# A change to a kernel

A Trainium2 kernel in raw Bass for eight cores. Each change is traced through the code before it is run; then its result is given, and at the end why.

## The inputs

From the reference program:

~~~python
D_MODEL = 1024
BATCH = 1
SEQ = 1024
DEPTH = 1
N_MIXERS = 2
N_CONV_LAYERS = (DEPTH + N_MIXERS - 1) // N_MIXERS
N_ATTN_LAYERS = DEPTH // N_MIXERS
CONV_KERNEL = 31
CONV_EXPAND = 2
HEAD_DIM = 128
HEADS_PER_GROUP = D_MODEL // HEAD_DIM
DILATED_GROUPS = ((128, 1), (512, 4), (2048, 16))
N_GROUPS = len(DILATED_GROUPS)
N_TOTAL_HEADS = N_GROUPS * HEADS_PER_GROUP
GROUP_WIDTH = HEADS_PER_GROUP * HEAD_DIM
QKV_WIDTH = N_GROUPS * 3 * GROUP_WIDTH
BLOCK = 128
ALIBI_MAX = 8.0
D_FF = 2816
FFN_KERNEL = 3
EPS = 1e-6
kernel_name = "hybrid_conformer_dilated_attn_convffn"
_drawn_inputs = setup_inputs
def setup_inputs(seed: int = 0) -> dict:
    key = jax.random.key(seed)
    ks = jax.random.split(key, 24)
    f32 = jnp.float32
    nrm = lambda k, shape, scale: jax.random.normal(k, shape, f32) * scale
    D, Lc, La = D_MODEL, N_CONV_LAYERS, N_ATTN_LAYERS
    return {
        "x": jax.random.normal(ks[0], (BATCH, SEQ, D), f32),
        "norm_mix": 1.0 + nrm(ks[1], (DEPTH, D), 0.02),
        "norm_ffn": 1.0 + nrm(ks[2], (DEPTH, D), 0.02),
        "cm_w_in": nrm(ks[3], (Lc, D, CONV_EXPAND * D), D ** -0.5),
        "cm_b_in": nrm(ks[4], (Lc, CONV_EXPAND * D), 0.02),
        "cm_dw": nrm(ks[5], (Lc, CONV_KERNEL, D), CONV_KERNEL ** -0.5),
        "cm_dw_b": nrm(ks[6], (Lc, D), 0.02),
        "cm_ln_g": 1.0 + nrm(ks[7], (Lc, D), 0.02),
        "cm_ln_b": nrm(ks[8], (Lc, D), 0.02),
        "cm_w_out": nrm(ks[9], (Lc, D, D), D ** -0.5),
        "cm_b_out": nrm(ks[10], (Lc, D), 0.02),
        "at_w_qkv": nrm(ks[11], (La, D, QKV_WIDTH), D ** -0.5),
        "at_q_norm": 1.0 + nrm(ks[12], (La, N_TOTAL_HEADS, HEAD_DIM), 0.02),
        "at_k_norm": 1.0 + nrm(ks[13], (La, N_TOTAL_HEADS, HEAD_DIM), 0.02),
        "at_w_out": nrm(ks[14], (La, GROUP_WIDTH, D), GROUP_WIDTH ** -0.5),
        "ff_w_up": nrm(ks[15], (DEPTH, D, 2 * D_FF), D ** -0.5),
        "ff_dw": nrm(ks[16], (DEPTH, FFN_KERNEL, 2 * D_FF), FFN_KERNEL ** -0.5),
        "ff_dw_b": nrm(ks[17], (DEPTH, 2 * D_FF), 0.02),
        "ff_w_down": nrm(ks[18], (DEPTH, D_FF, D), D_FF ** -0.5),
    }
def setup_inputs(seed=0):
    import zlib
    import numpy as np
    out = dict(_drawn_inputs(seed))
    spreads = {}
    factors = {'norm_mix': 4.163,
     'norm_ffn': 4.129,
     'cm_b_in': 4.276,
     'cm_ln_g': 4.179,
     'cm_ln_b': 5.058,
     'cm_b_out': 3.004,
     'ff_dw_b': 4.381,
     'cm_dw_b': 5.21}
    for name, (base, spread) in spreads.items():
        noise = np.random.default_rng([zlib.crc32(name.encode()), seed]).standard_normal(out[name].shape)
        drawn = base * np.exp(spread * noise) if base else spread * noise
        out[name] = __import__('jax').numpy.asarray(drawn.astype(out[name].dtype))
    for name, factor in factors.items():
        out[name] = (out[name] * factor).astype(out[name].dtype)
    return out
~~~

## The kernel

This version passes the check below.

~~~python
from contextlib import ExitStack
import concourse.bass as bass
from concourse import mybir
F32 = mybir.dt.float32
F32R = mybir.dt.float32r
ALU = mybir.AluOpType
ACT = mybir.ActivationFunctionType
P = 128
EPS = 1e-6
CORES = 8
PE_TILES = (6, 7)
SHIFTS, GROUP = 4, 32
def column_layout(KT, TAPS, NP, FFK):
    at, n = {}, 0
    for name, size in (("norm_mix", KT), ("norm_ffn", KT), ("b_in", 2 * KT), ("dw_b", KT), ("ln_g", KT), ("ln_b", KT),
                       ("b_out", KT), ("halo_mask", FFK - 1), ("dw", KT * TAPS), ("ff_dw", 2 * NP * FFK),
                       ("ff_dw_b", 2 * NP)):
        at[name] = n
        n += size
    return at, n
def conformer_ffn_core(nc, x, early_in, cols_in, diag_in, gate_in, value_in, w_in, w_out, w_up, w_down, out, TAPS, FFK):
    T, D = out.shape
    KT = D // P
    NP = w_up.shape[0]
    W = x.shape[2] * 2 // KT
    TC = T + FFK - 1
    PAD = TAPS - 1
    HALO = W - T
    assert HALO == PAD + FFK - 1 and T == P and KT == 8 and w_in.shape[0] == KT - 1
    at, NCOLS = column_layout(KT, TAPS, NP, FFK)
    EARLY = at["dw"]
    ROUNDS = -(-TAPS // SHIFTS)
    GROUPS = P // GROUP
    SPAN = TC + SHIFTS * (ROUNDS - 1)
    assert SPAN + SHIFTS - 1 == W + 1
    FIRST_TAPS = (18, 18, 18, 18, 18, 19, TAPS, TAPS)
    DVE_TILES = tuple(c for c in range(KT) if c not in PE_TILES)
    POOL_SUMS = [0]
    for taps in FIRST_TAPS:
        POOL_SUMS.append(POOL_SUMS[-1] + max(TAPS - taps - 1, 0))
    PRODUCTS_BEFORE = (0, 4, 15, 25, 35, 45, 56, 66)
    SQUARES_AFTER = (64, 73)
    SQUARED_LATE = (4, 5, 6, 7)
    COPIES_AFTER = (69, 76)
    GLU_AT = {0: {16: 1}, 1: {9: 2}, 2: {8: 3}, 3: {3: 4, 14: 5}, 4: {8: 6}, 5: {8: 7}}
    JOIN_AT, JOIN_POOL_AT = 1, 5
    RING = 6
    LOAD_COLS, LOADS, KEEP_WARM = 512, 7, 13
    RESIDUALS_FIRST = 4
    SQUARES_FOLDED = {3: (1, 2, 3), 4: (4,), 5: (5,), 6: (6,)}
    SHIFT_TILES, SHIFT_AFTER = (0, 1, 2), 5
    SHIFT_PRODUCT = 52
    SHIFTED_LATE, SHIFT_AT = 4, (4, 11)
    BIG, SMALL, UPS_FIRST = 8, 8, 4
    CH = 1
    LAG = 2
    WD = LAG + 1
    NCH = KT // CH
    SUMMED, SUMS_AFTER = (0, 4, 5), 5
    HALVES = (slice(0, KT // 2), slice(KT // 2, KT))
    B_GATE, B_A, B_STAT, B_PECONV = 0, 2, 7, (0, 2)
    B_SPREAD = 6
    B_IDLE = 5
    B_CONV = (4, 5)
    B_MEAN, B_VAR, B_RMS2 = 6, 7, 4
    B_OUT = (0, 1, 2, 3, 4, 5, 4, 5)
    B_DOWN = 6
    UP_BANKS = 6
    ctx = ExitStack()
    with ctx:
        def sb(name, shape, dt=F32):
            return ctx.enter_context(nc.sbuf_tensor(name, shape, dt))
        def sem(name):
            return ctx.enter_context(nc.semaphore(name))
        xT = sb("xT", [P, KT, W])
        sq = sb("sq", [P, KT, W])
        xg = sb("xg", [P, KT, W])
        first_tile = sb("first_tile", [P, 2, W])
        hT = sb("hT", [P, KT, W])
        uT = sb("uT", [P, KT, W + 1])
        vT = sb("vT", [P, KT, TC])
        zT = sb("zT", [P, KT, TC])
        x2T = sb("x2T", [P, KT, TC])
        std = sb("std", [P, W])
        rstd = sb("rstd", [P, W])
        sig = sb("sig", [P, 2, W])
        prods = sb("prods", [P, RING, TC])
        pool_acc = sb("pool_acc", [P, 2, TC])
        pool_sum = sb("pool_sum", [P, 2, TC])
        shifts = sb("shifts", [P, len(PE_TILES), GROUPS, SPAN])
        neg_shift = sb("neg_shift", [P, TC])
        off_sq = sb("off_sq", [P, TC])
        off_sum = sb("off_sum", [P, 2, TC])
        var = sb("var", [P, TC])
        cols = sb("cols", [P, NCOLS])
        ones = sb("ones", [P, P])
        ident = sb("ident", [P, P])
        spread = sb("spread", [P, LOAD_COLS], F32R)
        eps = sb("eps", [P, 1])
        unread = sb("unread", [P, 4])
        diag = sb("diag", [P, len(PE_TILES), ROUNDS * GROUPS * GROUP])
        counts = diag[:, 0, 0:LOAD_COLS].bitcast(mybir.dt.int32)
        big = sb("big", [P, BIG, 2, KT, P])
        small = sb("small", [P, SMALL, D])
        wd_hi = sb("wd_hi", [P, WD, D], F32R)
        wd_lo = sb("wd_lo", [P, WD, D], F32R)
        y_g = sb("y_g", [P, 2, T])
        y_v = sb("y_v", [P, 2, T])
        silu_g = sb("silu_g", [P, 2, T])
        act = sb("act", [P, 2, T])
        act_hi = sb("act_hi", [P, LAG + 1, T], F32R)
        act_lo = sb("act_lo", [P, LAG + 1, T], F32R)
        out_sb = sb("out_sb", [P, D])
        ps = ctx.enter_context(nc.psum_tensor("ps", [P, 8, 512], F32))
        def col(name, n=0):
            o = at[name] + n
            return cols[:, o:o + 1]
        def tap_col(c, j):
            return col("dw", c * TAPS + j)
        x_loaded = [sem(f"x_loaded{n}") for n in range(2)]
        cols_loaded, taps_loaded, stored = sem("cols_loaded"), sem("taps_loaded"), sem("stored")
        gate0_loaded = [sem(f"gate0_loaded{n}") for n in range(2)]
        gate1_loaded = sem("gate1_loaded")
        big_loaded = [sem(f"big_loaded{n}") for n in range(BIG)]
        small_loaded = [sem(f"small_loaded{n}") for n in range(SMALL)]
        ones_ready, ident_zero, ident_ready = sem("ones_ready"), sem("ident_zero"), sem("ident_ready")
        diag_loaded = [sem(f"diag_loaded{n}") for n in range(len(PE_TILES))]
        counts_ready, spread_ready = sem("counts_ready"), sem("spread_ready")
        x_squared = sem("x_squared")
        x_folded, rms1_summed, std1_ready, rstd1_ready, h1_ready = (
            sem("x_folded"), sem("rms1_summed"), sem("std1_ready"), sem("rstd1_ready"), sem("h1_ready"))
        xg_ready, first_scaled = sem("xg_ready"), sem("first_scaled")
        gate_done, a_done, sig_raw, sig_ready, glu_ready = (
            sem("gate_done"), sem("a_done"), sem("sig_raw"), sem("sig_ready"), sem("glu_ready"))
        dve_tap = [sem("dve_tap_even"), sem("dve_tap_odd")]
        dve_conv, dve_joined, product_ready, pool_tap, pe_conv, pe_conv_out = (
            sem("dve_conv"), sem("dve_joined"), sem("product_ready"), sem("pool_tap"), sem("pe_conv"),
            sem("pe_conv_out"))
        shift_summed, shift_ready, shifted, v_squared, off_ready, squares_ready, edge_ready, spread_out, copied, squares_folded, off_folded, late_squares, late_off = (
            sem("shift_summed"), sem("shift_ready"), sem("shifted"), sem("v_squared"),
            sem("off_ready"), sem("squares_ready"), sem("edge_ready"), sem("spread_out"), sem("copied"),
            sem("squares_folded"), sem("off_folded"), sem("late_squares"), sem("late_off"))
        off_squared, centred, var_ready, std_ready, rstd_ready, scaled, z_ready = (
            sem("off_squared"), sem("centred"), sem("var_ready"), sem("std_ready"),
            sem("rstd_ready"), sem("scaled"), sem("z_ready"))
        out_done, x2_ready, x2_squared, x2_folded, rms2_summed, std2_ready, rstd2_raw, rstd2_ready, h2_ready = (
            sem("out_done"), sem("x2_ready"), sem("x2_squared"), sem("x2_folded"), sem("rms2_summed"),
            sem("std2_ready"), sem("rstd2_raw"), sem("rstd2_ready"), sem("h2_ready"))
        x2g_ready, first_up_ready = sem("x2g_ready"), sem("first_up_ready")
        up_g, up_v, g_first, v_first, g_second, v_second, g_taps, v_taps = (
            sem("up_g"), sem("up_v"), sem("g_first"), sem("v_first"), sem("g_second"), sem("v_second"),
            sem("g_taps"), sem("v_taps"))
        silu_ready, act_ready, act_hi_ready, act_lo_ready, wd_hi_ready, wd_lo_ready, down_done = (
            sem("silu_ready"), sem("act_ready"), sem("act_hi_ready"), sem("act_lo_ready"), sem("wd_hi_ready"),
            sem("wd_lo_ready"), sem("down_done"))
        summed = [sem(f"summed{n}") for n in range(2)]
        out_ready = [sem(f"out_ready{n}") for n in range(2)]
        def conv_slot(n, e):
            return ps[:, B_CONV[n % 2], e * 256:e * 256 + TC]
        shifted_ready = {c: (pe_conv_out, n + 1) for n, c in enumerate(PE_TILES)}
        for n, c in enumerate(DVE_TILES):
            shifted_ready[c] = (shifted, 1) if c < SHIFTED_LATE else (dve_conv, n + 1)
        squared = {c: 1 for c in range(SHIFTED_LATE)}
        for n, c in enumerate(SQUARED_LATE):
            squared[c] = n + 2
        def up_tile(p, half):
            return first_tile[:, half, 0:TC] if p == 0 else ps[:, (2 * p + half) % UP_BANKS, 0:TC]
        block = ctx.enter_context(nc.Block())
        @block.sync
        def _(sp):
            def load_big(n, src):
                sp.dma_start(big[:, n % BIG].rearrange("p g k c -> p (g k c)"), src).then_inc(big_loaded[n % BIG], 16)
            def load_small(n, src):
                sp.dma_start(small[:, n % SMALL], src).then_inc(small_loaded[n % SMALL], 16)
            sp.dma_start(xT[:, HALVES[0], :].rearrange("p k w -> p (k w)"), x[0]).then_inc(x_loaded[0], 16)
            sp.dma_start(big[:, 0, 0, HALVES[0]].rearrange("p k c -> p (k c)"), gate_in[0]).then_inc(gate0_loaded[0], 16)
            sp.dma_start(xT[:, HALVES[1], :].rearrange("p k w -> p (k w)"), x[1]).then_inc(x_loaded[1], 16)
            sp.dma_start(big[:, 0, 0, HALVES[1]].rearrange("p k c -> p (k c)"), gate_in[1]).then_inc(gate0_loaded[1], 16)
            sp.dma_start(big[:, 0, 1].rearrange("p k c -> p (k c)"), value_in).then_inc(big_loaded[0], 16)
            sp.dma_start(big[:, 1, 0].rearrange("p k c -> p (k c)"), w_in[0][:, 0:D]).then_inc(gate1_loaded, 16)
            sp.dma_start(cols[:, EARLY:], cols_in).then_inc(taps_loaded, 16)
            sp.dma_start(big[:, 1, 1].rearrange("p k c -> p (k c)"), w_in[0][:, D:]).then_inc(big_loaded[1], 16)
            for c in range(2, KT):
                load_big(c, w_in[c - 1])
            sp.wait_ge(spread_ready, 1)
            for n in range(len(PE_TILES)):
                sp.dma_start(diag[:, n], diag_in[n]).then_inc(diag_loaded[n], 16)
            for m in range(KT):
                load_small(m, w_out[m])
            sp.wait_ge(pe_conv, len(PE_TILES))
            for p in range(BIG):
                sp.wait_ge(a_done, p + 1)
                load_big(KT + p, w_up[p])
                if p >= UPS_FIRST:
                    sp.wait_ge(out_done, p - UPS_FIRST + 1)
                    load_small(KT + p - UPS_FIRST, w_down[p - UPS_FIRST])
            for p in range(BIG - UPS_FIRST, SMALL):
                sp.wait_ge(out_done, p + 1)
                load_small(KT + p, w_down[p])
            for p in range(NP - SMALL):
                if p + BIG < NP:
                    sp.wait_ge(up_v, p + 1)
                    load_big(KT + BIG + p, w_up[p + BIG])
                sp.wait_ge(wd_lo_ready, p + 1)
                load_small(KT + SMALL + p, w_down[p + SMALL])
            sp.wait_ge(out_ready[0], 1)
            sp.dma_start(out[:, 0:D // 2], out_sb[:, 0:D // 2]).then_inc(stored, 16)
            sp.wait_ge(stored, 2 * 16)
        @block.gpsimd
        def _(pool):
            g = nc.gpsimd
            g.iota(counts, pattern=[[7919, LOAD_COLS]], base=-4194304, channel_multiplier=40503).then_inc(counts_ready, 1)
            g.memset(ones[:, :], 1.0 / D).then_inc(ones_ready, 1)
            g.memset(eps[:, :], EPS).then_inc(ones_ready, 1)
            g.memset(ident[:, :], 0.0).then_inc(ident_zero, 1)
            for c in PE_TILES:
                g.memset(uT[:, c, W:], 0.0).then_inc(edge_ready, 1)
            pool.wait_ge(ident_zero, 1)
            g.affine_select(out=ident[:, :], in_=ident[:, :], compare_op=ALU.not_equal, fill=1.0, base=0,
                            pattern=[[-1, P]], channel_multiplier=1).then_inc(ident_ready, 1)
            number = 0
            for c in range(KT):
                count = TAPS - FIRST_TAPS[c]
                for i in range(2, count + 1):
                    pool.wait_ge(product_ready, number + min(i + 1, count))
                    summed_so_far = POOL_SUMS[c] + (i - 2 if i == count else max(i - 3, 0))
                    if summed_so_far:
                        pool.wait_ge(pool_tap, summed_so_far)
                    acc = pool_acc[:, i % 2, :]
                    if i < count:
                        before = prods[:, (number + i - 2) % RING, :] if i < 4 else acc
                        ins = g.tensor_tensor(acc, before, prods[:, (number + i) % RING, :], ALU.add)
                    else:
                        n = DVE_TILES.index(c)
                        if n >= 2:
                            pool.wait_ge(dve_conv, n - 1)
                        dst = pool_sum[:, n % 2, :]
                        ins = g.tensor_tensor(dst, pool_acc[:, 0, :], pool_acc[:, 1, :], ALU.add)
                    ins.then_inc(pool_tap, 1)
                number += count
            pool.wait_ge(v_squared, 1)
            g.tensor_tensor(sq[:, 0:2, 0:TC], sq[:, 0:2, 0:TC], sq[:, 2:4, 0:TC], ALU.add).then_inc(squares_folded, 1)
            pool.wait_ge(squares_folded, 1)
            g.tensor_tensor(sq[:, 0, 0:TC], sq[:, 0, 0:TC], sq[:, 1, 0:TC], ALU.add).then_inc(squares_folded, 1)
            pool.wait_ge(shifted, 1)
            pool.wait_ge(*shifted_ready[4])
            g.tensor_tensor(off_sum[:, 0, :], vT[:, 3, :], vT[:, 4, :], ALU.add).then_inc(off_folded, 1)
            pool.wait_ge(h2_ready, KT)
            for p in range(NP):
                pool.wait_ge(wd_hi_ready, p + 1)
                g.tensor_tensor(wd_lo[:, p % WD, :], small[:, p % SMALL, :], wd_hi[:, p % WD, :].bitcast(F32),
                                ALU.subtract).then_inc(wd_lo_ready, 1)
        @block.scalar
        def _(a):
            s = nc.scalar
            a.dma_start(cols[:, 0:EARLY], early_in).then_inc(cols_loaded, 16)
            a.wait_ge(ones_ready, 2)
            def load_table(func, n):
                s.activation(unread[:, n:n + 1], eps[:, :], func)
            load_table(ACT.Sqrt, 0)
            a.wait_ge(x_loaded[0], 16)
            a.wait_ge(cols_loaded, 16)
            for k in range(KT):
                if k == KT // 2:
                    a.wait_ge(x_loaded[1], 16)
                s.activation(xg[:, k, :], xT[:, k, :], ACT.Copy, scale=col("norm_mix", k)).then_inc(xg_ready, 1)
            a.wait_ge(rms1_summed, 1)
            s.activation(std[:, :], ps[:, B_STAT, 0:W], ACT.Sqrt, bias=eps[:, :]).then_inc(std1_ready, 1)
            load_table(ACT.Sigmoid, 1)
            def sigmoid(c):
                if c == 0:
                    a.wait_ge(first_scaled, 1)
                    gate = first_tile[:, 0, :]
                else:
                    a.wait_ge(gate_done, c + 1)
                    gate = ps[:, B_GATE + c % 2, 0:W]
                if c >= 2:
                    a.wait_ge(glu_ready, c - 1)
                s.activation(sig[:, c % 2, :], gate, ACT.Sigmoid,
                             bias=col("b_in", KT + c)).then_inc(sig_raw, 1)
                a.wait_ge(sig_raw, c + 1)
                s.activation(sig[:, c % 2, 0:HALO], sig[:, c % 2, 0:HALO], ACT.Copy,
                             scale=col("halo_mask")).then_inc(sig_ready, 1)
            products = [(c, i) for c in range(KT) for i in range(TAPS - FIRST_TAPS[c])]
            def product(number):
                c, i = products[number]
                j = FIRST_TAPS[c] + i
                if i == 0:
                    a.wait_ge(glu_ready, c + 1)
                if number >= RING:
                    m, k = products[number - RING]
                    a.wait_ge(pool_tap, POOL_SUMS[m] + (k - 1 if k >= 2 else k + 1))
                s.activation(prods[:, number % RING, :], uT[:, c, j:j + TC], ACT.Copy,
                             scale=tap_col(c, j)).then_inc(product_ready, 1)
            def shift():
                a.wait_ge(shift_summed, 1)
                s.activation(neg_shift[:, :], ps[:, B_MEAN, 0:TC], ACT.Copy,
                             scale=-KT / len(SHIFT_TILES)).then_inc(shift_ready, 1)
            def square(first, end):
                a.wait_ge(*shifted_ready[end - 1])
                s.activation(sq[:, first:end, 0:TC], vT[:, first:end, :], ACT.Square).then_inc(v_squared, 1)
            def copy_shifts(n):
                a.wait_ge(spread_out, n + 1)
                s.activation(shifts[:, n].rearrange("p (b g) t -> p b (g t)", b=2), ps[:, B_SPREAD:B_SPREAD + 2, 0:GROUPS // 2 * SPAN],
                             ACT.Copy).then_inc(copied, 1)
            a.wait_ge(taps_loaded, 16)
            ends = PRODUCTS_BEFORE[1:] + (len(products),)
            for c in range(KT):
                sigmoid(c)
                for number in range(PRODUCTS_BEFORE[c], ends[c]):
                    product(number)
                    if number == SHIFT_PRODUCT:
                        shift()
                    if number == SQUARES_AFTER[0]:
                        square(0, SHIFTED_LATE)
                    if number == SQUARES_AFTER[1]:
                        square(SQUARED_LATE[0], SQUARED_LATE[0] + 1)
                    if number in COPIES_AFTER:
                        copy_shifts(COPIES_AFTER.index(number))
            load_table(ACT.Sqrt, 2)
            for c in SQUARED_LATE[1:]:
                square(c, c + 1)
            a.wait_ge(off_ready, 1)
            s.activation(off_sq[:, :], ps[:, B_MEAN, 0:TC], ACT.Square).then_inc(off_squared, 1)
            a.wait_ge(var_ready, 1)
            s.activation(std[:, 0:TC], var[:, :], ACT.Sqrt, bias=eps[:, :]).then_inc(std_ready, 1)
            for k in range(KT):
                a.wait_ge(scaled, k // CH + 1)
                s.activation(zT[:, k, :], vT[:, k, :], ACT.Silu, scale=col("ln_g", k),
                             bias=col("ln_b", k)).then_inc(z_ready, 1)
            load_table(ACT.Sqrt, 3)
            for m in range(KT):
                a.wait_ge(x2_ready, m + 1)
                s.activation(sq[:, m, 0:TC], x2T[:, m, :], ACT.Square).then_inc(x2_squared, 1)
                s.activation(xg[:, m, 0:TC], x2T[:, m, :], ACT.Copy, scale=col("norm_ffn", m)).then_inc(x2g_ready, 1)
            a.wait_ge(rms2_summed, 1)
            s.activation(std[:, 0:TC], ps[:, B_RMS2, 0:TC], ACT.Sqrt, bias=eps[:, :]).then_inc(std2_ready, 1)
            def split_down(p):
                a.wait_ge(small_loaded[p % SMALL], 16 * (p // SMALL + 2))
                if p >= WD:
                    a.wait_ge(down_done, p - WD + 1)
                s.activation(wd_hi[:, p % WD, :], small[:, p % SMALL, :], ACT.Copy).then_inc(wd_hi_ready, 1)
            for p in range(NP):
                split_down(p)
                for half, y, done, first in ((0, y_g, up_g, g_first), (1, y_v, up_v, v_first)):
                    f = p + half * NP
                    if p == 0:
                        a.wait_ge(first_up_ready, half + 1)
                    else:
                        a.wait_ge(done, p + 1)
                    if p >= 2:
                        a.wait_ge(act_ready, p - 1)
                    s.activation(y[:, p % 2, :], up_tile(p, half)[:, FFK - 1:], ACT.Identity,
                                 scale=col("ff_dw", (FFK - 1) * 2 * NP + f), bias=col("ff_dw_b", f)).then_inc(first, 1)
                a.wait_ge(g_taps, p + 1)
                s.activation(silu_g[:, p % 2, :], y_g[:, p % 2, :], ACT.Silu).then_inc(silu_ready, 1)
                a.wait_ge(act_ready, p + 1)
                if p > LAG:
                    a.wait_ge(down_done, p - LAG)
                s.activation(act_hi[:, p % (LAG + 1), :], act[:, p % 2, :], ACT.Copy).then_inc(act_hi_ready, 1)
            a.wait_ge(summed[1], 1)
            s.activation(out_sb[:, D // 2:], ps[:, B_DOWN + 1, :], ACT.Copy).then_inc(out_ready[1], 1)
            a.wait_ge(out_ready[1], 1)
            a.dma_start(out[:, D // 2:], out_sb[:, D // 2:]).then_inc(stored, 16)
        @block.vector
        def _(dve):
            v = nc.vector
            dve.wait_ge(counts_ready, 1)
            v.tensor_scalar(spread[:, :], counts, 0.6180339, None, ALU.mult).then_inc(spread_ready, 1)
            def square(tiles):
                v.tensor_tensor(sq[:, tiles, :], xT[:, tiles, :], xT[:, tiles, :], ALU.mult).then_inc(x_squared, 1)
            def fold(first, tiles):
                v.tensor_tensor(sq[:, first:first + tiles, :], sq[:, first:first + tiles, :],
                                sq[:, first + tiles:first + 2 * tiles, :], ALU.add).then_inc(x_folded, 1)
            dve.wait_ge(x_loaded[0], 16)
            square(HALVES[0])
            dve.wait_ge(x_squared, 1)
            fold(0, 2)
            dve.wait_ge(x_folded, 1)
            fold(0, 1)
            dve.wait_ge(x_loaded[1], 16)
            square(HALVES[1])
            dve.wait_ge(x_squared, 2)
            fold(KT // 2, 2)
            def scale_first(half, bank, done):
                dve.wait_ge(done, 1)
                v.tensor_tensor(first_tile[:, half, :], ps[:, bank, 0:W], rstd[:, :],
                                ALU.mult).then_inc(first_scaled, 1)
            def scale_x(tiles):
                v.tensor_tensor(hT[:, tiles, :], xg[:, tiles, :], rstd[:, :].unsqueeze(1).broadcast_to([P, KT // 2, W]),
                                ALU.mult).then_inc(h1_ready, 1)
            def glu(c):
                dve.wait_ge(sig_ready, c + 1)
                if c == 0:
                    dve.wait_ge(first_scaled, 2)
                    value = first_tile[:, 1, :]
                else:
                    dve.wait_ge(a_done, c + 1)
                    value = ps[:, B_A + c % 2, 0:W]
                v.scalar_tensor_tensor(out=uT[:, c, 0:W], in0=value, scalar=col("b_in", c),
                                       in1=sig[:, c % 2, :], op0=ALU.add, op1=ALU.mult).then_inc(glu_ready, 1)
            next_glu = [0]
            def glu_up_to(c):
                while next_glu[0] <= c:
                    glu(next_glu[0])
                    next_glu[0] += 1
            dve.wait_ge(std1_ready, 1)
            v.reciprocal(rstd[:, :], std[:, :]).then_inc(rstd1_ready, 1)
            dve.wait_ge(rstd1_ready, 1)
            dve.wait_ge(cols_loaded, 16)
            dve.wait_ge(xg_ready, KT // 2)
            scale_x(HALVES[0])
            scale_first(0, B_GATE, gate_done)
            dve.wait_ge(xg_ready, KT)
            scale_x(HALVES[1])
            scale_first(1, B_A, a_done)
            glu_up_to(0)
            def join(n, ends):
                c = DVE_TILES[n]
                for e in range(2):
                    dve.wait_ge(dve_tap[e], ends[e])
                other = conv_slot(n, FIRST_TAPS[c] % 2)
                v.tensor_tensor(vT[:, c, :], vT[:, c, :], other, ALU.add).then_inc(dve_joined, 1)
            def join_pool(n):
                c = DVE_TILES[n]
                dve.wait_ge(dve_joined, n + 1)
                dve.wait_ge(pool_tap, POOL_SUMS[c + 1])
                v.tensor_tensor(vT[:, c, :], vT[:, c, :], pool_sum[:, n % 2, :], ALU.add).then_inc(dve_conv, 1)
            dve.wait_ge(taps_loaded, 16)
            taps_done = [0, 0]
            for n, c in enumerate(DVE_TILES):
                glu_up_to(c)
                dve.wait_ge(glu_ready, c + 1)
                ends = tuple(taps_done)
                taps = FIRST_TAPS[c]
                for j in range(taps):
                    e = j % 2
                    if j >= 2:
                        dve.wait_ge(dve_tap[e], taps_done[e])
                    elif n >= 2:
                        dve.wait_ge(dve_joined, n - 1)
                    acc, src, w = conv_slot(n, e), uT[:, c, j:j + TC], tap_col(c, j)
                    if j == 0:
                        ins = v.tensor_scalar(acc, src, w, col("dw_b", c), ALU.mult, ALU.add)
                    elif j == 1 and c >= SHIFTED_LATE:
                        dve.wait_ge(shift_ready, 1)
                        ins = v.scalar_tensor_tensor(out=acc, in0=src, scalar=w, in1=neg_shift[:, :], op0=ALU.mult,
                                                     op1=ALU.add)
                    elif j == 1:
                        ins = v.tensor_scalar(acc, src, w, None, ALU.mult)
                    else:
                        dst = vT[:, c, :] if j == taps - 1 else acc
                        ins = v.scalar_tensor_tensor(out=dst, in0=src, scalar=w, in1=acc, op0=ALU.mult, op1=ALU.add)
                    ins.then_inc(dve_tap[e], 1)
                    taps_done[e] += 1
                    if n and j == JOIN_AT:
                        join(n - 1, ends)
                    if n and j == JOIN_POOL_AT:
                        join_pool(n - 1)
                    if (c, j) == SHIFT_AT:
                        dve.wait_ge(shift_ready, 1)
                        dve.wait_ge(dve_conv, n)
                        v_n = vT[:, 0:SHIFTED_LATE, :]
                        v.tensor_tensor(v_n, v_n, neg_shift[:, :].unsqueeze(1).broadcast_to([P, SHIFTED_LATE, TC]),
                                        ALU.add).then_inc(shifted, 1)
                    if j in GLU_AT.get(c, {}):
                        glu_up_to(GLU_AT[c][j])
            join(n, taps_done)
            join_pool(n)
            assert next_glu[0] == KT
            def pe_out(n):
                c = PE_TILES[n]
                dve.wait_ge(pe_conv, n + 1)
                v.scalar_tensor_tensor(out=vT[:, c, :], in0=ps[:, B_PECONV[n], 0:TC], scalar=col("dw_b", c),
                                       in1=neg_shift[:, :], op0=ALU.add, op1=ALU.add).then_inc(pe_conv_out, 1)
            pe_out(0)
            dve.wait_ge(dve_conv, len(DVE_TILES))
            dve.wait_ge(pe_conv_out, 1)
            v.tensor_tensor(off_sum[:, 1, :], vT[:, 5, :], vT[:, 6, :], ALU.add).then_inc(late_off, 1)
            for n, c in enumerate((5, 6)):
                dve.wait_ge(v_squared, squared[c])
                if n:
                    dve.wait_ge(late_squares, n)
                v.tensor_tensor(sq[:, 4, 0:TC], sq[:, 4, 0:TC], sq[:, c, 0:TC], ALU.add).then_inc(late_squares, 1)
            pe_out(1)
            def over_tiles(ap, width=TC):
                return ap.unsqueeze(1).broadcast_to([P, CH, width])
            dve.wait_ge(squares_ready, 1)
            dve.wait_ge(off_squared, 1)
            v.tensor_tensor(var[:, :], ps[:, B_VAR, 0:TC], off_sq[:, :], ALU.subtract).then_inc(var_ready, 1)
            for n in range(NCH):
                v_n = vT[:, n * CH:(n + 1) * CH, :]
                v.tensor_tensor(v_n, v_n, over_tiles(ps[:, B_MEAN, 0:TC]), ALU.subtract).then_inc(centred, 1)
                if n == 0:
                    dve.wait_ge(std_ready, 1)
                    v.reciprocal(rstd[:, 0:TC], std[:, 0:TC]).then_inc(rstd_ready, 1)
                    dve.wait_ge(rstd_ready, 1)
                dve.wait_ge(centred, n + 1)
                v.tensor_tensor(v_n, v_n, over_tiles(rstd[:, 0:TC]), ALU.mult).then_inc(scaled, 1)
            for m in range(KT):
                dve.wait_ge(out_done, m + 1)
                v.scalar_tensor_tensor(out=x2T[:, m, :], in0=ps[:, B_OUT[m], 0:TC], scalar=col("b_out", m),
                                       in1=xT[:, m, PAD:], op0=ALU.add, op1=ALU.add).then_inc(x2_ready, 1)
                for k in SQUARES_FOLDED.get(m, ()):
                    dve.wait_ge(x2_squared, k + 1)
                    if k > 1:
                        dve.wait_ge(x2_folded, k - 1)
                    v.tensor_tensor(sq[:, 0, 0:TC], sq[:, 0, 0:TC], sq[:, k, 0:TC], ALU.add).then_inc(x2_folded, 1)
            dve.wait_ge(std2_ready, 1)
            dve.wait_ge(scaled, NCH)
            v.reciprocal(rstd[:, 0:TC], std[:, 0:TC]).then_inc(rstd2_raw, 1)
            o = at["halo_mask"]
            dve.wait_ge(rstd2_raw, 1)
            v.tensor_tensor(rstd[:, 0:FFK - 1], rstd[:, 0:FFK - 1], cols[:, o:o + FFK - 1], ALU.mult).then_inc(rstd2_ready, 1)
            dve.wait_ge(rstd2_ready, 1)
            dve.wait_ge(x2_ready, KT)
            for k in range(KT):
                v.scalar_tensor_tensor(out=hT[:, k, 0:TC], in0=x2T[:, k, :], scalar=col("norm_ffn", k),
                                       in1=rstd[:, 0:TC], op0=ALU.mult, op1=ALU.mult).then_inc(h2_ready, 1)
            for half, done in ((0, up_g), (1, up_v)):
                dve.wait_ge(done, 1)
                v.tensor_tensor(up_tile(0, half), ps[:, half, 0:TC], rstd[:, 0:TC], ALU.mult).then_inc(first_up_ready, 1)
            for p in range(NP):
                for half, y, first, second, taps in ((0, y_g, g_first, g_second, g_taps),
                                                     (1, y_v, v_first, v_second, v_taps)):
                    f, up = p + half * NP, up_tile(p, half)
                    y_p = y[:, p % 2, :]
                    dve.wait_ge(first, p + 1)
                    v.scalar_tensor_tensor(out=y_p, in0=up[:, 1:1 + T], scalar=col("ff_dw", 2 * NP + f), in1=y_p,
                                           op0=ALU.mult, op1=ALU.add).then_inc(second, 1)
                    dve.wait_ge(second, p + 1)
                    v.scalar_tensor_tensor(out=y_p, in0=up[:, 0:T], scalar=col("ff_dw", f), in1=y_p,
                                           op0=ALU.mult, op1=ALU.add).then_inc(taps, 1)
                dve.wait_ge(silu_ready, p + 1)
                dve.wait_ge(v_taps, p + 1)
                if p >= 2:
                    dve.wait_ge(act_lo_ready, p - 1)
                v.tensor_tensor(act[:, p % 2, :], silu_g[:, p % 2, :], y_v[:, p % 2, :], ALU.mult).then_inc(act_ready, 1)
                dve.wait_ge(act_hi_ready, p + 1)
                v.tensor_tensor(act_lo[:, p % (LAG + 1), :], act[:, p % 2, :], act_hi[:, p % (LAG + 1), :].bitcast(F32),
                                ALU.subtract).then_inc(act_lo_ready, 1)
            dve.wait_ge(summed[0], 1)
            v.tensor_copy(out_sb[:, 0:D // 2], ps[:, B_DOWN, :]).then_inc(out_ready[0], 1)
        @block.tensor
        def _(pe):
            mm = nc.tensor.matmul
            def keep_busy(times):
                for n in range(times):
                    mm(ps[:, B_IDLE, 0:LOAD_COLS], spread[:, 0:P], spread[:, :], start=True, stop=True)
            pe.wait_ge(spread_ready, 1)
            keep_busy(LOADS)
            def rms1():
                pe.wait_ge(ones_ready, 2)
                for n, k in enumerate(SUMMED):
                    pe.wait_ge(x_folded, 3 if n else 2)
                    ins = mm(ps[:, B_STAT, 0:W], ones[:, :], sq[:, k, :], start=(n == 0), stop=(n == len(SUMMED) - 1))
                ins.then_inc(rms1_summed, 1)
            def spread_shifts(n):
                c = PE_TILES[n]
                if n == 0:
                    pe.wait_ge(ident_ready, 1)
                    pe.wait_ge(edge_ready, len(PE_TILES))
                else:
                    pe.wait_ge(copied, n)
                pe.wait_ge(glu_ready, c + 1)
                for g in range(GROUPS):
                    for s in range(SHIFTS):
                        to = slice(s * GROUP, (s + 1) * GROUP)
                        b, first = B_SPREAD + g // 2, g % 2 * SPAN
                        ins = mm(ps[to, b, first:first + SPAN], ident[:, g * GROUP:(g + 1) * GROUP], uT[:, c, s:s + SPAN],
                                 start=True, stop=True, skip_group_check=True)
                ins.then_inc(spread_out, 1)
            def convolve(n, rounds):
                bank = B_PECONV[n]
                if rounds[0] == 0:
                    pe.wait_ge(diag_loaded[n], 16)
                    pe.wait_ge(copied, n + 1)
                for q in rounds:
                    for g in range(GROUPS):
                        to, m = slice(g * GROUP, (g + 1) * GROUP), (q * GROUPS + g) * GROUP
                        ins = mm(ps[to, bank, 0:TC], diag[:, n, m:m + GROUP],
                                 shifts[:, n, g, q * SHIFTS:q * SHIFTS + TC], start=(q == 0), stop=(q == ROUNDS - 1),
                                 skip_group_check=True)
                if rounds[-1] == ROUNDS - 1:
                    ins.then_inc(pe_conv, 1)
            for c in range(KT):
                for half, bank, signal in ((0, B_GATE, gate_done), (1, B_A, a_done)):
                    if c == KT - 1 and half:
                        spread_shifts(0)
                    if c == 1 and half == 0:
                        pe.wait_ge(gate1_loaded, 16)
                    elif c or half:
                        pe.wait_ge(big_loaded[c], 16)
                    if c >= 2:
                        pe.wait_ge(glu_ready, c - 1)
                    for k in range(KT):
                        if c == half == 0:
                            pe.wait_ge(gate0_loaded[k * 2 // KT], 16)
                            pe.wait_ge(xg_ready, k + 1)
                        if c == 1 and half == 0:
                            pe.wait_ge(h1_ready, k * 2 // KT + 1)
                        ins = mm(ps[:, bank + c % 2, 0:W], big[:, c % BIG, half, k, :], (hT if c else xg)[:, k, :],
                                 start=(k == 0), stop=(k == KT - 1))
                        if c == half == 0 and k == SUMS_AFTER:
                            rms1()
                    ins.then_inc(signal, 1)
                if c == SHIFT_AFTER:
                    pe.wait_ge(dve_conv, len(SHIFT_TILES))
                    for k in SHIFT_TILES:
                        ins = mm(ps[:, B_MEAN, 0:TC], ones[:, :], vT[:, k, :], start=(k == SHIFT_TILES[0]),
                                 stop=(k == SHIFT_TILES[-1]))
                    ins.then_inc(shift_summed, 1)
            def stats():
                pe.wait_ge(off_folded, 1)
                mm(ps[:, B_MEAN, 0:TC], ones[:, :], off_sum[:, 0, :], start=True, stop=False)
                pe.wait_ge(late_off, 1)
                mm(ps[:, B_MEAN, 0:TC], ones[:, :], off_sum[:, 1, :], start=False, stop=False)
                pe.wait_ge(squares_folded, 2)
                mm(ps[:, B_VAR, 0:TC], ones[:, :], sq[:, 0, 0:TC], start=True, stop=False)
                pe.wait_ge(late_squares, 2)
                mm(ps[:, B_VAR, 0:TC], ones[:, :], sq[:, 4, 0:TC], start=False, stop=False)
                pe.wait_ge(*shifted_ready[KT - 1])
                mm(ps[:, B_MEAN, 0:TC], ones[:, :], vT[:, KT - 1, :], start=False, stop=True).then_inc(off_ready, 1)
                pe.wait_ge(v_squared, squared[KT - 1])
                mm(ps[:, B_VAR, 0:TC], ones[:, :], sq[:, KT - 1, 0:TC], start=False, stop=True).then_inc(squares_ready, 1)
            convolve(0, range(ROUNDS // 2))
            spread_shifts(1)
            convolve(0, range(ROUNDS // 2, ROUNDS))
            convolve(1, range(ROUNDS))
            stats()
            keep_busy(KEEP_WARM)
            def out_tile(m, k):
                ins = mm(ps[:, B_OUT[m], 0:TC], small[:, m, k * P:(k + 1) * P], zT[:, k, :],
                         start=(k == 0), stop=(k == KT - 1))
                if k == KT - 1:
                    ins.then_inc(out_done, 1)
            for m in range(KT // 2):
                pe.wait_ge(small_loaded[m], 16)
            for k in range(KT):
                pe.wait_ge(z_ready, k + 1)
                for m in range(KT // 2):
                    out_tile(m, k)
            for m in range(KT // 2, KT):
                pe.wait_ge(small_loaded[m], 16)
                if m >= 6:
                    pe.wait_ge(x2_ready, m - 1)
                for k in range(KT):
                    out_tile(m, k)
            def residual(tiles):
                for k in tiles:
                    pe.wait_ge(x2_ready, k + 1)
                    n = k * P % 512
                    mm(ps[:, B_DOWN + k * P // 512, n:n + P], x2T[:, k, FFK - 1:], ident[:, :], start=(n == 0), stop=False,
                       is_transpose=True, skip_group_check=True)
            pe.wait_ge(x2_folded, KT - 2)
            mm(ps[:, B_RMS2, 0:TC], ones[:, :], sq[:, 0, 0:TC], start=True, stop=False)
            pe.wait_ge(ident_ready, 1)
            residual(range(RESIDUALS_FIRST))
            pe.wait_ge(x2_squared, KT)
            mm(ps[:, B_RMS2, 0:TC], ones[:, :], sq[:, KT - 1, 0:TC], start=False, stop=True).then_inc(rms2_summed, 1)
            residual(range(RESIDUALS_FIRST, KT))
            def up(p):
                pe.wait_ge(big_loaded[p % BIG], 16 * (p // BIG + 2))
                for half, signal, free in ((0, up_g, g_taps), (1, up_v, v_taps)):
                    if p >= UP_BANKS // 2:
                        pe.wait_ge(free, p - UP_BANKS // 2 + 1)
                    for k in range(KT):
                        h2 = hT[:, k, 0:TC]
                        if p == 0:
                            pe.wait_ge(x2g_ready, k + 1)
                            h2 = xg[:, k, 0:TC]
                        elif p == 1 and half == 0:
                            pe.wait_ge(h2_ready, k + 1)
                        ins = mm(ps[:, (2 * p + half) % UP_BANKS, 0:TC], big[:, p % BIG, half, k, :], h2,
                                 start=(k == 0), stop=(k == KT - 1))
                    ins.then_inc(signal, 1)
            def down(p, banks=(0, 1)):
                pe.wait_ge(wd_lo_ready, p + 1)
                pe.wait_ge(act_hi_ready, p + 1)
                for n in banks:
                    c = slice(n * 512, (n + 1) * 512)
                    for i, (lhs, rhs) in enumerate(((act_hi, wd_hi), (act_hi, wd_lo), (act_lo, wd_hi))):
                        if i == 2:
                            pe.wait_ge(act_lo_ready, p + 1)
                        ins = mm(ps[:, B_DOWN + n, :], lhs[:, p % (LAG + 1), :], rhs[:, p % WD, c], start=False,
                                 stop=(p == NP - 1 and i == 2), skip_group_check=True)
                    if p == NP - 1:
                        ins.then_inc(summed[n], 1)
                return ins
            for p in range(NP):
                up(p)
                if p >= LAG:
                    down(p - LAG).then_inc(down_done, 1)
            for p in range(NP - LAG, NP):
                down(p)
def kernel(x, norm_mix, norm_ffn, cm_w_in, cm_b_in, cm_dw, cm_dw_b, cm_ln_g, cm_ln_b, cm_w_out, cm_b_out,
           at_w_qkv, at_q_norm, at_k_norm, at_w_out, ff_w_up, ff_dw, ff_dw_b, ff_w_down):
    import numpy as np
    import concourse.bacc as bacc
    from concourse.bass_utils import run_bass_kernel_spmd
    seq, d = x.shape[1:]
    taps, ffk, ff = cm_dw.shape[1], ff_dw.shape[1], ff_w_down.shape[1]
    kt, npair, t = d // P, ff // P, seq // CORES
    halo = taps - 1 + ffk - 1
    w = t + halo
    def columns(vec):
        return np.asarray(vec).reshape(-1, P).T
    w_in = np.asarray(cm_w_in)[0].reshape(kt, P, 2, kt, P)[:, :, ::-1].transpose(3, 1, 2, 0, 4).reshape(kt, P, -1)
    w_out = np.asarray(cm_w_out)[0].reshape(kt, P, kt, P).transpose(2, 1, 0, 3).reshape(kt, P, -1)
    w_up = np.asarray(ff_w_up)[0].reshape(kt, P, 2, npair, P).transpose(3, 1, 2, 0, 4).reshape(npair, P, -1)
    w_down = np.asarray(ff_w_down)[0].reshape(npair, P, d)
    gate, value = w_in[0][:, :d].reshape(P, 2, d // 2).transpose(1, 0, 2), w_in[0][:, d:]
    dw = np.asarray(cm_dw)[0].reshape(taps, kt, P).transpose(2, 1, 0)
    rounds = -(-taps // SHIFTS)
    diag = np.zeros((len(PE_TILES), SHIFTS, GROUP, rounds, P // GROUP, GROUP), np.float32)
    row = np.arange(GROUP)
    for n, c in enumerate(PE_TILES):
        for j in range(taps):
            diag[n, j % SHIFTS, row, j // SHIFTS, :, row] = dw[:, c, j].reshape(-1, GROUP).T
    shared = {k: np.ascontiguousarray(v) for k, v in
              (("diag", diag.reshape(len(PE_TILES), P, -1)), ("gate", gate), ("value", value), ("w_in", w_in[1:]), ("w_out", w_out), ("w_up", w_up), ("w_down", w_down))}
    x_padded = np.concatenate([np.zeros((halo, d), np.float32), np.asarray(x)[0]], axis=0)
    in_maps = []
    for core in range(CORES):
        mask = np.full((P, ffk - 1), 0.0 if core == 0 else 1.0, np.float32)
        table = np.concatenate(
            [columns(norm_mix), columns(norm_ffn), columns(cm_b_in), columns(cm_dw_b), columns(cm_ln_g),
             columns(cm_ln_b), columns(cm_b_out), mask, dw.reshape(P, -1), columns(ff_dw), columns(ff_dw_b)], axis=1)
        early = column_layout(kt, taps, npair, ffk)[0]["dw"]
        x_core = x_padded[core * t:core * t + w].reshape(w, 2, kt // 2, P).transpose(1, 3, 2, 0).reshape(2, P, -1)
        arrays = {"x": np.ascontiguousarray(x_core), "early": np.ascontiguousarray(table[:, :early]),
                  "cols": np.ascontiguousarray(table[:, early:]), **shared}
        in_maps.append({f"in_{k}": v for k, v in arrays.items()})
    nc = bacc.Bacc("TRN2", target_bir_lowering=False)
    aps = {k: nc.dram_tensor(f"in_{k}", v.shape, F32, kind="ExternalInput").ap() for k, v in arrays.items()}
    out = nc.dram_tensor("out", (t, d), F32, kind="ExternalOutput").ap()
    conformer_ffn_core(nc, aps["x"], aps["early"], aps["cols"], aps["diag"], aps["gate"], aps["value"], aps["w_in"],
                       aps["w_out"], aps["w_up"], aps["w_down"], out, taps, ffk)
    r = run_bass_kernel_spmd(nc, in_maps, core_ids=list(range(CORES)))
    return np.concatenate([r.results[core]["out"] for core in range(CORES)], axis=0).reshape(x.shape)
~~~

## The check

Each version is built for the chip and then run in the instruction-level simulator with its race detector on. The run must end, and the outputs must be finite and agree with the reference within bounds. A version can fail by a data race, a semaphore race, a deadlock, NaN or inf, wrong values, a read of memory that it has not written, or a refusal by the build. The simulator fills memory that was never written with NaN and refuses most reads of bytes that still belong to an earlier tile.

## Change 1, to the kernel above

~~~diff
--- before.py
+++ after.py
@@ -563,11 +563,12 @@
                 else:
                     pe.wait_ge(copied, n)
                 pe.wait_ge(glu_ready, c + 1)
-                for g in range(GROUPS):
-                    for s in range(SHIFTS):
-                        to = slice(s * GROUP, (s + 1) * GROUP)
+                for d in range(SHIFTS):
+                    for g in range(GROUPS):
+                        s = (g + d) % SHIFTS
+                        rows, to = slice(g * GROUP, (g + 1) * GROUP), slice(s * GROUP, (s + 1) * GROUP)
                         b, first = B_SPREAD + g // 2, g % 2 * SPAN
-                        ins = mm(ps[to, b, first:first + SPAN], ident[:, g * GROUP:(g + 1) * GROUP], uT[:, c, s:s + SPAN],
+                        ins = mm(ps[to, b, first:first + SPAN], ident[rows, rows], uT[rows, c, s:s + SPAN],
                                  start=True, stop=True, skip_group_check=True)
                 ins.then_inc(spread_out, 1)
             def convolve(n, rounds):
~~~

### Trace

1. The diff has one hunk, inside `spread_shifts`.
   - The loops `for g` and `for s` become `for d` and `for g`, with `s = (g + d) % SHIFTS`.
   - `ident[:, g * GROUP:(g + 1) * GROUP]` becomes `ident[rows, rows]`, and `uT[:, c, s:s + SPAN]` becomes `uT[rows, c, s:s + SPAN]`.
   - The destination expression, banks 6 and 7, `spread_out` and the flags are untouched.

2. Is the loop coverage complete? With SHIFTS = GROUPS = 4:
   - d=0 gives (g,s) = (0,0),(1,1),(2,2),(3,3).
   - d=1 gives (0,1),(1,2),(2,3),(3,0).
   - d=3 gives (0,3),(1,0),(2,1),(3,2).

   For each g, s takes all four values, so all 16 blocks are written once. `d` and `rows` collide with no name used in the tensor block. Closed.

3. Are the values the same? Before, 128 rows contracted against 32 columns of the identity, leaving rows 32g..32g+31 of uT. Now the 32x32 diagonal block of `ident` contracts against the same 32 rows. The dropped products were zeros. For g=3, s=2, the output at partitions 64..95 receives uT[96:128, c, 2:2+SPAN], as before. Closed by `affine_select`, which puts 1.0 on the diagonal.

4. Are the sizes and bounds right? W = 128+30+2 = 160, TC = 130, ROUNDS = 8 and SPAN = 130+28 = 158. The largest read ends at 3+158 = 161 = W+1, the width of uT. Column W is zeroed by `g.memset(uT[:, c, W:], 0.0)`, waited on through `edge_ready`. PSUM columns run to 316 of 512. Closed.

5. Are the operands legal? `lhsT` and `rhs` both start at partition 32g, and the output starts at 32s. The Trainium skill's TensorE page allows tile positions at 0/32/64/96 on both sides, taken from those start partitions. Both operands are fp32 in SBUF. Nothing here gives a refusal.

6. Do the `start=True` flags harm neighbours? In bank 6, quadrant 1, both the g=1 and g=0 writes clear the written-bits, but only bits are cleared. Each group is a single matmul over disjoint columns (0..157 and 158..315), so nothing is accumulated afterwards. Closed.

7. Does the last increment still cover the set? The final matmul is (3,2), carrying `.then_inc(spread_out, 1)`. The TensorE page states that matmuls start and end in program order, across packed tiles too. ScalarE's `a.wait_ge(spread_out, n + 1)` therefore sees all 16 completed. For n=1, `pe.wait_ge(copied, n)` protects banks 6 and 7 from overwrite before the copy. Closed.

8. What orders the 16 matmuls among themselves? Before, each used all four row groups, so no two belonged to different row tiles. Now matmul g lies in row tile g. Bank is `B_SPREAD + g // 2`: row tiles 0 and 1 share bank 6, and tiles 2 and 3 share bank 7. Numbering issue order from 0:
   - Bank 6, quadrant 1: (1,1) at 1 and (0,1) at 4.
   - Bank 6, quadrant 2: (1,2) at 5 and (0,2) at 8.
   - Bank 6, quadrant 3: (1,3) at 9 and (0,3) at 12.
   - Bank 7, quadrant 3: (3,3) at 3 and (2,3) at 6.

   The rotation separates row tiles by quadrant inside one d trip, but the next trip returns to the same bank and quadrant from another row tile three issues later.

9. Can such a pair overlap? The TensorE page measures about 4 ns between starts of packed tiles, and all 16 positions of 32x32 can be in flight. (1,1) and (0,1) use different row groups, so array occupancy does not hold the second back. A stream of 158 columns takes at least 158/2.4, about 66 ns, against roughly 12 ns for three issues. There is no wait inside the loop. In-order completion does not separate their writing intervals.

10. Does disjointness of columns rescue it? The PSUM page says different row tiles cannot access one bank at the same time and that software must synchronise them. Two row tiles writing one bank and quadrant were measured to raise `PSUM_COLLISION`, and the page's rule guards by bank and quadrant, not by address. The pairs in step 8 match that case. By the wider vendor wording even (0,0) and (1,1), in one bank and different quadrants, are forbidden.

11. Downstream: `copy_shifts` and `convolve` keep their waits. `convolve` uses full-row `lhsT`, so it adds no row-tile pair of its own.

12. Values, bounds and semaphores hold. The fault that remains is unordered writes by row tiles 0 and 1 into bank 6, and 2 and 3 into bank 7. The forecast is a reported PSUM bank conflict at `spread_shifts(0)`. The doubt is whether the checker treats tiled matmuls on one queue as concurrent; if it goes by queue order alone, the version would pass.

Verdict before the run: it fails with a data race (chance of passing: 35 in 100).

### Result

The version failed with a data race.

~~~text
PsumBankConflict: PSUM bank conflict (core 0): PE WRITE(ps) and the earlier PE WRITE(ps) both use PSUM bank 6, partitions 32-63, and nothing orders them: the earlier instruction is PE instruction #135 and engine PE is only synchronized with PE instructions through #125. PSUM collision: two Tensor Engine matmuls from different row tiles (stationary operands at SBUF partitions 32 and 0, tiling mode 32x32) write the same PSUM bank quadrant (partitions 32-63 and 32-63) without ordering. The PE array runs different row tiles of one tiling mode concurrently; on trn2 this is NRT error 1004 (PSUM_COLLISION) at 4 or more fp32 columns per matmul and silently wrong sums at 1-2 columns.
Prior Instruction I-1934 :  PE Matmult out=[dt.float32@ps_set+134302:[[4096, 32], [1, 158]]] in=[dt.float32@uT_set+42183:[[1288, 32], [1, 158]], dt.float32@ident_set+4128:[[128, 32], [1, 32]]] start_tensor_calc=True stop_tensor_calc=True tile_size=(32, 32) tile_position=(32, 32) 
Current Instruction I-1937 :  PE Matmult out=[dt.float32@ps_set+134144:[[4096, 32], [1, 158]]] in=[dt.float32@uT_set+967:[[1288, 32], [1, 158]], dt.float32@ident_set:[[128, 32], [1, 32]]] start_tensor_calc=True stop_tensor_calc=True tile_size=(32, 32) tile_position=(0, 32) 
~~~

## Trying a fix

Steps 8 to 10 found this fault. Prior I-1934, tile_position (32, 32), is (g, s) = (1, 1); current I-1937, at (0, 32), is (0, 1). Both write bank 6, partitions 32-63. Ordering successive `d` trips is enough, since each trip's writes use distinct quadrants per bank.

~~~diff
--- before.py
+++ after.py
@@ -301,5 +301,5 @@
                 s.activation(sq[:, first:end, 0:TC], vT[:, first:end, :], ACT.Square).then_inc(v_squared, 1)
             def copy_shifts(n):
-                a.wait_ge(spread_out, n + 1)
+                a.wait_ge(spread_out, (n + 1) * SHIFTS)
                 s.activation(shifts[:, n].rearrange("p (b g) t -> p b (g t)", b=2), ps[:, B_SPREAD:B_SPREAD + 2, 0:GROUPS // 2 * SPAN],
                              ACT.Copy).then_inc(copied, 1)
@@ -565,4 +565,6 @@
                 pe.wait_ge(glu_ready, c + 1)
                 for d in range(SHIFTS):
+                    if d:
+                        pe.wait_ge(spread_out, n * SHIFTS + d)
                     for g in range(GROUPS):
                         s = (g + d) % SHIFTS
@@ -571,5 +573,5 @@
                         ins = mm(ps[to, b, first:first + SPAN], ident[rows, rows], uT[rows, c, s:s + SPAN],
                                  start=True, stop=True, skip_group_check=True)
-                ins.then_inc(spread_out, 1)
+                    ins.then_inc(spread_out, 1)
             def convolve(n, rounds):
                 bank = B_PECONV[n]
~~~

Each trip's last matmul raises `spread_out`, and the next trip waits for it, so any two row tiles meeting in one bank quadrant are ordered. Counts reach 4 and 8, as ScalarE now waits. Trip d=0 of n=1 already waits on `copied`, so no count runs ahead. The risk is a checker that does not extend the last matmul's increment to the trip's earlier ones; its "through" numbering makes that unlikely. Chance of passing: 90 in 100.

The patched version passed the check.

The run confirms that one wait per `d` trip satisfies the check. It does not show that 32x32 row tiles in one bank but different quadrants, still unordered inside a trip, are safe on a chip, where the patched version was not run. The patch cures the reported fault: the pairs that share a quadrant always lie in different trips. It gives up overlap between trips and keeps the narrowed operands and the rotation.

## Why change 1 failed

The deciding rule stands in the message and in the Trainium skill's PSUM page: two row tiles of one tiling mode may not write one bank and quadrant at once, and software must order them. Before the change every matmul here contracted over all 128 rows, so there was only one row tile, and `B_SPREAD + g // 2` could safely put two groups in one bank.

A run of the failing version on a chip would be harmed: that page measured error 1004 at 4 or more columns, and here there are 158. It was not run on one.

The trace in hindsight. The forecast was right, and by the real cause. Step 8 decided it, and recounting 4d + g confirms every issue number in its list. Step 10 rightly refused to let disjoint columns excuse the pair. The doubt left open in step 12, whether queue order alone would satisfy the checker, was a guess about the tool; the message settles it, since it treats row tiles of one tiling mode as concurrent. The wider wording in step 10, which forbids even (0,0) beside (1,1), is not what the check enforces: the patched version leaves that pair unordered and passes. The pairs in bank 7 are not named by the message; the waits between trips order them as well.

To carry over. When a change narrows matmuls' contraction rows so that they fall in different row tiles of the array, list which PSUM bank and quadrant each row tile writes: two row tiles of one tiling mode may not write one bank and quadrant without ordering, even with disjoint columns and one in-order queue.
